# A change to a kernel

A Trainium2 kernel in Tile. Each change is traced through the code before it is run; then its result is given, and at the end why.

## The inputs

From the reference program:

~~~python
D_MODEL = 2048
BATCH = 1
SEQ = 512
DEPTH = 1
CHUNK = 64
PLE_DIM = 256
EPS = 1e-6
RET_HEADS = 8
RET_HEAD_DIM = 128
RET_WIDTH = RET_HEADS * RET_HEAD_DIM
ROPE_THETA = 10000.0
SSM_WIDTH = 1024
SSM_GROUP_SIZE = 16
SSM_GROUPS = SSM_WIDTH // SSM_GROUP_SIZE
SSM_STATE = 64
DT_MIN = 1e-3
DT_MAX = 1e-1
IN_COLS = 4 * RET_WIDTH + SSM_WIDTH
N_EXPERT_GROUPS = 4
EXPERTS_PER_GROUP = 8
N_EXPERTS = N_EXPERT_GROUPS * EXPERTS_PER_GROUP
TOP_K_INNER = 2
D_EXPERT = 512
MOE_BLOCK = 128
kernel_name = 'hybrid_retention_s5_hmoe_block'
~~~

The reference program's inputs, by name, type and shape:

~~~text
x: float32 [1, 512, 2048]
p: float32 [1, 1, 512, 256]
norm_mix: float32 [1, 2048]
w_in: float32 [1, 2048, 5120]
ret_gn_w: float32 [1, 1024]
ssm_lam_re: float32 [1, 64, 64]
ssm_lam_im: float32 [1, 64, 64]
ssm_log_dt: float32 [1, 64]
ssm_b_re: float32 [1, 64, 64, 16]
ssm_b_im: float32 [1, 64, 64, 16]
ssm_c_re: float32 [1, 64, 16, 64]
ssm_c_im: float32 [1, 64, 16, 64]
ssm_d: float32 [1, 1024]
w_glu: float32 [1, 1024, 1024]
w_branch_a: float32 [1, 1024, 2048]
w_branch_b: float32 [1, 1024, 2048]
w_merge: float32 [1, 2048, 4096]
w_out: float32 [1, 2048, 2048]
norm_ffn: float32 [1, 2048]
w_router_group: float32 [1, 2048, 4]
b_router_group: float32 [1, 4]
w_router_expert: float32 [1, 2048, 32]
b_router_expert: float32 [1, 32]
w_exp_gate: float32 [1, 32, 2048, 512]
w_exp_up: float32 [1, 32, 2048, 512]
w_exp_down: float32 [1, 32, 512, 2048]
norm_ple: float32 [1, 2048]
w_ple_gate: float32 [1, 2048, 2048]
w_ple: float32 [1, 256, 2048]
norm_f: float32 [2048]
~~~

## The kernel

This version passes the check below. Parts that the changes do not touch are left out, as marked.

~~~python
import math
from contextlib import ExitStack
import numpy as np
import concourse.bass as bass
import concourse.tile as tile
from concourse import mybir
from concourse._compat import with_exitstack
FT = mybir.dt.float32
FR = mybir.dt.float32r
BF = mybir.dt.bfloat16
I32 = mybir.dt.int32
AF = mybir.ActivationFunctionType
OP = mybir.AluOpType
PSUM = bass.MemoryType.PSUM
DRAM = bass.MemoryType.DRAM
T, D = 512, 2048
H, DH = 8, 128
G, P, C = 64, 64, 16
NJ = G // 2
L = 4
NCH = T // L
BP = 4
W = 1024
EPS = 1e-6
CAP = 64
E, F = 32, 512
PW_LRE, PW_LIM, PW_LDT = 0, NJ, 2 * NJ
PW_BRE = 3 * NJ
PW_BIM = PW_BRE + NJ * C
PW_CRE = PW_BIM + NJ * C
PW_CIM = PW_CRE + NJ * C
PW_D = PW_CIM + NJ * C
PW_N = PW_D + NJ
@with_exitstack
def kernel_body(ctx, tc, A, out, dbg=None, upto=99):
    nc = tc.nc
    V, S, GP, PE = nc.vector, nc.scalar, nc.gpsimd, nc.tensor
    const = ctx.enter_context(tc.tile_pool(name="const", bufs=1))
    wpool = tc.alloc_tile_pool(name="wpool", bufs=2)
    acc_pool = ctx.enter_context(tc.tile_pool(name="acc", bufs=4, space=PSUM))
    ps_pool = ctx.enter_context(tc.tile_pool(name="ps", bufs=4, space=PSUM))
    dram = ctx.enter_context(tc.tile_pool(name="dram", bufs=1, space=DRAM))
    def ps(name="ps"):
        return ps_pool.tile([128, 512], FT, name=name, tag="ps")
    def tap(name, ap):
        if dbg is not None and name in dbg:
            GP.dma_start(dbg[name], ap)
    tbl_d = dram.tile([(E + 2 * T // CAP) * CAP, 4], FT, name="tbl_d")
    NT_ = (E * CAP + 2 * T) // 128
    tini = const.tile([128, NT_, 4], FT, name="tini")
# ... lines 51 to 53 left out
    def split(src, hi, lo):
        S.activation(hi, src, AF.Copy)
        V.tensor_sub(lo, src, hi.bitcast(FT))
    def load_w(pool, w, q, c0, pri=4000, bufs=None, rows=None, parts=False):
        with tc.high_priority(offset=pri):
            wh = pool.tile([128, 4, 512], FR, name="wh", tag="wh", bufs=bufs)
            wl = pool.tile([128, 4, 512], FR, name="wl", tag="wl", bufs=bufs)
            st = pool.tile([128, 4, 512], FT, name="wst", tag="wst")
            wv = w[q * 512:(q + 1) * 512, c0:c0 + 512].rearrange("(k p) c -> p k c", p=128)
            if not parts:
                nc.sync.dma_start(st, wv)
            if parts:
                def part(k):
                    nc.sync.dma_start(st[:, k], wv[:, k])
                    split(st[:, k], wh[:, k], wl[:, k])
                return wh, wl, part
            if rows is None:
                split(st, wh, wl)
            else:
                for k in range(4):
                    sc = rows[:, q * 4 + k:q * 4 + k + 1]
                    S.activation(wh[:, k, :], st[:, k, :], AF.Copy, scale=sc)
                    V.scalar_tensor_tensor(wl[:, k, :], st[:, k, :], sc, wh[:, k, :].bitcast(FT),
                                           op0=OP.mult, op1=OP.subtract)
        return wh, wl
    def products(acc, i, wt, a, mode, start, stop):
        hi, lo = a
        wh, wl = wt
        for k in range(4):
            first, last = start and k == 0, stop and k == 3
            if mode == "feat":
                s0, s1 = (t[:, k, i * 128:(i + 1) * 128] for t in (wh, wl))
                m0, m1 = hi[:, k, :], lo[:, k, :]
            else:
                if mode == "tok":
                    s0, s1 = (t[:, k, i * 128:(i + 1) * 128] for t in (hi, lo))
                else:
                    s0, s1 = (t.rearrange("p k (n s) -> p k s n", s=L)[:, k, i, :] for t in (hi, lo))
                m0, m1 = wh[:, k, :], wl[:, k, :]
            PE.matmul(acc, s0, m0, start=first, stop=False)
            PE.matmul(acc, s0, m1, start=False, stop=False)
            PE.matmul(acc, s1, m0, start=False, stop=last)
    def dense(w, k_rows, c0, act, mode, evac, pool=None, pre=None, bufs=None, rows=None):
        accs = [acc_pool.tile([128, 512], FT, name=f"acc{i}", tag="acc") for i in range(4)]
        nq = k_rows // 512
        for q in range(nq):
            wt = pre[q] if pre else load_w(pool or wpool, w, q, c0, bufs=bufs, rows=rows)
            for i in range(4):
                products(accs[i], i, wt, act[q], mode, q == 0, q == nq - 1)
        with tc.high_priority(offset=4000):
            for i in range(4):
                evac(i, accs[i])
    x_d, xT_d = A["x"], A["xT"]
    nmix = const.tile([128, 16], FT, name="nmix")
    nc.sync.dma_start(nmix, A["norm_mix"])
    eps_c = const.tile([128, 1], FT, name="eps_c")
    V.memset(eps_c, EPS)
    rs_n = const.tile([128, L], FT, name="rs_n")
    rs_t = const.tile([128, 4], FT, name="rs_t")
    rs_dram = dram.tile([T], FT, name="rs_dram")
    def rstd(dst, ss, n):
        S.activation(dst, ss, AF.Sqrt, bias=eps_c, scale=1.0 / n)
        V.reciprocal(dst, dst)
    hpool = tc.alloc_tile_pool(name="hpool", bufs=1)
    gpool = tc.alloc_tile_pool(name="gpool", bufs=2)
    rsb = gpool.tile([128, T], FT, name="rsb", bufs=1)
    s5p = tc.alloc_tile_pool(name="s5p", bufs=1)
    x0 = tc.alloc_tile_pool(name="x0", bufs=4)
    hT, wu = [], []
    ss_n = const.tile([128, L], FT, name="ss_n")
    def sum_squares(s):
        xs = x0.tile([128, D], FT, name="xs", tag="xs", bufs=2)
        nc.sync.dma_start(xs, x_d.rearrange("(n s) d -> n s d", s=L)[:, s, :])
        if s % 2:
            S.activation(xs, xs, AF.Square, accum_out=ss_n[:, s:s + 1])
        else:
            V.scalar_tensor_tensor(xs, xs, 1.0, xs, op0=OP.mult, op1=OP.mult, accum_out=ss_n[:, s:s + 1])
    for q in range(4):
        st = x0.tile([128, 4, 512], FT, name="xst", tag="xst")
        if q:
            nc.sync.dma_start(st, xT_d[q * 512:(q + 1) * 512, :].rearrange("(k p) t -> p k t", p=128))
        else:
            w0 = load_w(wpool, A["w_in"], 0, 4096, pri=0, parts=True)
        hi = hpool.tile([128, 4, 512], FR, name=f"hTh{q}")
        lo = hpool.tile([128, 4, 512], FR, name=f"hTl{q}")
# ... lines 139 to 146 left out
        hT.append((hi, lo))
        wu.append(load_w(wpool, A["w_in"], q, 4096, pri=0) if q else w0[:2])
        if q in (1, 2):
            sum_squares(2 * q - 2)
            sum_squares(2 * q - 1)
    ident = const.tile([128, 128], FT, name="ident")
    nc.sync.dma_start(ident, A["c_ident"])
    par = s5p.tile([128, PW_N], FT, name="par")
# ... lines 155 to 160 left out
    s5 = tc.alloc_tile_pool(name="s5", bufs=1, reuse_waits="tile")
    u = s5.tile([128, G, L, C], FT, name="u")
    def t2k(shape, name):
        return s5.tile(shape, FT, name=name, tag="t2k", bufs=6)
    for cb in range(2):
        def ev_u(i, p, cb=cb):
            S.activation(u[:, cb * 32:(cb + 1) * 32, i, :], p.rearrange("p (g c) -> p g c", c=C), AF.Copy,
                         scale=rs_n[:, i:i + 1])
        dense(A["w_in"], D, 4096 + cb * 512, hT, "ssm", ev_u, pre=None if cb else wu)
    tap("u", u)
    emask = s5p.tile([128, 2, C], FT, name="emask")
    nc.sync.dma_start(emask, A["c_emask"])
    NS = 24
    sm = s5p.tile([128, NS, NJ], FT, name="sm")
    X = V
    def r(i):
        return sm[:, i, :]
    def tt(o, a, b, op):
        X.tensor_tensor(o, a, b, op=op)
    def ts(o, a, s1, s2, o0, o1):
        X.tensor_scalar(o, a, s1, s2, op0=o0, op1=o1)
    MAG = 12582912.0
# ... lines 183 to 200 left out
    def horner(o, z, cf):
        ts(o, z, cf[0], cf[1], OP.mult, OP.add)
        for c in cf[2:]:
            tt(o, o, z, OP.mult)
            ts(o, o, c, 0.0, OP.add, OP.add)
# ... lines 206 to 238 left out
    lp = s5p.tile([128, 3, NJ, L + 1], FT, name="lp")
# ... lines 240 to 286 left out
    def bc(a):
        return a[:, :, None].to_broadcast([128, NJ, C])
    bt = [t2k([128, NJ, C], f"bt{i}") for i in range(4)]
    tt(bt[0], b_re, bc(fr), OP.mult)
# ... lines 291 to 296 left out
    shm = s5.tile([128, L - 1, 128], FT, name="shm")
    nc.sync.dma_start(shm, A["c_shift"])
    NB = NJ // BP
    wb = [s5.tile([128, BP, 2, L, C], FT, name=f"wb{i}") for i in range(2)]
    m3 = s5.tile([128, BP, 2, L, C], FT, name="m3")
    cbk = [s5.tile([128, BP, 2, C], FT, name=f"cbk{i}") for i in range(2)]
    for t in wb + cbk:
        GP.memset(t, 0.0)
    xst = s5.tile([128, NCH + 1, 2, NJ], FT, name="xst")
    GP.memset(xst[:, 0], 0.0)
    def halves(dst, a, b, op, eng=V):
        for g in range(2):
            q = slice(g * 64, (g + 1) * 64)
            eng.tensor_tensor(dst[q, :, g], a[q], b[q], op=op)
    mt = [s5.tile([128, BP, L, C], FT, name=f"mt{i}") for i in range(2)]
    sh4 = [128, BP, L, C]
    for b in range(NB):
        j0 = b * BP
        js = slice(j0, j0 + BP)
        def cc(a):
            return a[:, js, None, :].to_broadcast(sh4)
        def lrev(i):
            return lprev[:, i, js, :, None].to_broadcast(sh4)
        if b == 0:
            lprev = s5.tile([128, 2, NJ, L], FT, name="lprev")
# ... lines 322 to 339 left out
        kt_ = s5.tile([128, 128], FT, name="kt_")
# ... lines 341 to 343 left out
        k3 = s5.tile([128, BP, 2, C], FT, name="k3", tag="k3", bufs=2)
# ... lines 345 to 376 left out
        py = ps("py")
# ... lines 378 to 383 left out
    ar = s5.tile([128, 2, NJ], FT, name="ar")
    ai = s5.tile([128, 2, NJ], FT, name="ai")
# ... lines 386 to 389 left out
    st1 = s5.tile([128, 2, NJ], FT, name="st1")
    st2 = s5.tile([128, 2, NJ], FT, name="st2")
# ... lines 392 to 397 left out
    yT_d = dram.tile([8, 128, T], FT, name="yT_d")
    def add_cross(b):
        j0 = b * BP
        js = slice(j0, j0 + BP)
        def cc(a):
            return a[:, js, None, :].to_broadcast(sh4)
        def lpo(i):
            return lp[:, i, js, 1:L + 1, None].to_broadcast(sh4)
        V.tensor_tensor(mt[0], lpo(0), cc(c_re), op=OP.mult)
        V.tensor_tensor(mt[1], lpo(1), cc(c_im), op=OP.mult)
# ... lines 408 to 412 left out
        py = ps("py")
# ... lines 414 to 426 left out
        V.tensor_tensor(yf, yf, gt, op=OP.mult)
        return yf
    def put_y(b, yf):
        pT = ps("pT")
        for t in range(L):
            PE.transpose(pT[:, t * 128:(t + 1) * 128], yf[:, t * 128:(t + 1) * 128], ident)
        yT = t2k([128, NCH, L], "yT")
        S.activation(yT.rearrange("p n t -> p t n"), pT.rearrange("p (t n) -> p t n", t=L), AF.Copy)
        nc.sync.dma_start(yT_d[b], yT.rearrange("p n t -> p (n t)"))
    gates_d = dram.tile([32, 128, T], FT, name="gates_d")
    def gate_block(cb):
        def ev_g(i, p):
            g = gpool.tile([128, 512], FT, name="gt", tag="gt")
            V.tensor_tensor(g, p, rsb, op=OP.mult)
            S.activation(g, g, AF.Sigmoid)
            nc.sync.dma_start(gates_d[cb * 4 + i], g)
        dense(A["w_merge"], D, cb * 512, hT, "feat", ev_g)
# ... lines 444 to 451 left out
    for b in range(4, 8):
        put_y(b, yfs[b - 4])
    if dbg is not None and "ys5" in dbg:
        GP.dma_start(dbg["ys5"], yT_d)
    s5.release()
    s5p.release()
    gate_block(7)
    ys_d = dram.tile([8, 128, T], FT, name="ys_d")
    glu = tc.alloc_tile_pool(name="glu", bufs=2, reuse_waits="tile")
    yT, yTs = [], []
    for q in range(2):
        t = glu.tile([128, 4, 512], FT, name=f"yTf{q}", bufs=1)
        nc.sync.dma_start(t, yT_d[4 * q:4 * q + 4].rearrange("k p t -> p k t"))
        hi = glu.tile([128, 4, 512], FR, name=f"yTh{q}", bufs=1)
        lo = glu.tile([128, 4, 512], FR, name=f"yTl{q}", bufs=1)
# ... lines 467 to 469 left out
    for cb in range(2):
        def ev_glu(i, p, cb=cb):
            g = glu.tile([128, 512], FT, name="gl", tag="gl")
            S.activation(g, p, AF.Sigmoid)
            V.tensor_tensor(g, g, yT[cb][:, i, :], op=OP.mult)
            nc.sync.dma_start(ys_d[cb * 4 + i], g)
        dense(A["w_glu"], W, cb * 512, yTs, "feat", ev_glu)
    glu.release()
    if dbg is not None and "gates" in dbg:
        GP.dma_start(dbg["gates"], gates_d)
    gpool.release()
    ypool = tc.alloc_tile_pool(name="ypool", bufs=1, side="right", reuse_waits="tile")
    rpool = tc.alloc_tile_pool(name="rpool", bufs=2, reuse_waits="tile")
    yr_d = dram.tile([8, 128, T], FT, name="yr_d")
    gnw = rpool.tile([128, H], FT, name="gnw", bufs=1)
    nc.sync.dma_start(gnw, A["ret_gn_w"])
    rope = rpool.tile([128, 2, 4, 64], FT, name="rope", bufs=1)
# ... lines 487 to 489 left out
    for hb in range(2):
        qk = []
        for which in range(2):
            dst = rpool.tile([128, 4, 512], FT, name=f"qkT{which}", bufs=1)
            def ev_qk(i, p, which=which, dst=dst):
# ... lines 495 to 497 left out
                r0 = rpool.tile([128, 4, 2, 64], FT, name="r0")
                r1 = rpool.tile([128, 4, 2, 64], FT, name="r1", bufs=1)
# ... lines 500 to 508 left out
                S.activation(dst[:, :, i * 128:(i + 1) * 128], pt.rearrange("p (h x) -> p h x", h=4), AF.Copy,
                             scale=1.0 if which == 0 else DH ** -0.5)
            dense(A["w_in"], D, which * W + hb * 512, hT, "tok", ev_qk)
            qk.append(dst)
        v = rpool.tile([128, 4, 512], FT, name="v", bufs=1)
        def ev_v(i, p, v=v):
            S.activation(v[:, i, :], p, AF.Copy, scale=rs_t[:, i:i + 1])
        dense(A["w_in"], D, 2 * W + hb * 512, hT, "tok", ev_v)
        y = rpool.tile([128, 4, 512], FT, name="yr", bufs=1)
        for h in range(4):
            hh = hb * 4 + h
            dec = rpool.tile([128, 512], FT, name="dec")
            nc.sync.dma_start(dec, A["c_decay"][hh])
            sts = []
            for kt in range(4):
                n = T - kt * 128
                pst = ps("pst")
                PE.matmul(pst[:, :n], qk[1][:, h, kt * 128:(kt + 1) * 128], qk[0][:, h, kt * 128:],
                          start=True, stop=True)
                sm_ = rpool.tile([128, n], FT, name=f"sc{kt}", bufs=1)
                V.tensor_tensor(sm_, pst[:, :n], dec[:, :n], op=OP.mult)
                sts.append(sm_)
            py = ps("py")
            for qt in range(4):
                for kt in range(qt + 1):
                    o = (qt - kt) * 128
                    PE.matmul(py[:, qt * 128:(qt + 1) * 128], sts[kt][:, o:o + 128],
                              v[:, kt, h * 128:(h + 1) * 128], start=kt == 0, stop=kt == qt)
            for qt in range(4):
                bs = rpool.tile([128, 6], FT, name="bs", bufs=4)
                mv = rpool.tile([128, 2], FT, name="mv", bufs=4)
                V.bn_stats(bs, py[:, qt * 128:(qt + 1) * 128])
                V.bn_aggr(mv, bs)
                sd = rpool.tile([128, 1], FT, name="sd", bufs=4)
# ... lines 543 to 546 left out
        def ev_gg(i, p, y=y):
            sg = rpool.tile([128, 512], FT, name="sg", tag="sg")
            S.activation(sg, p, AF.Sigmoid, scale=rs_t[:, i:i + 1])
            V.scalar_tensor_tensor(sg, p, rs_t[:, i:i + 1], sg, op0=OP.mult, op1=OP.mult)
            GP.tensor_tensor(y[:, i, :], y[:, i, :], sg, op=OP.mult)
        dense(A["w_in"], D, 3 * W + hb * 512, hT, "tok", ev_gg)
        tap(f"yr{hb}", y)
        for h in range(4):
# ... lines 555 to 557 left out
            t = rpool.tile([128, 512], FT, name="yrT", tag="sg")
# ... lines 559 to 562 left out
    mpool = tc.alloc_tile_pool(name="mpool", bufs=1, reuse_waits="tile")
    bpool = tc.alloc_tile_pool(name="bpool", bufs=2, reuse_waits="tile")
    def a8(name, tag):
        return mpool.tile([128, 4, 512], FR, name=name, tag=tag)
# ... lines 567 to 571 left out
    mb[3] = bpool.tile([128, 4, 512], FT, name="mb3", bufs=1)
    for br, (src, wname, g0) in enumerate(((ys_d, "w_branch_b", 16), (yr_d, "w_branch_a", 0))):
        act = []
        for q in range(2):
            with tc.high_priority(offset=4000):
                t = wpool.tile([128, 4, 512], FT, name="yl", tag="wst")
                nc.sync.dma_start(t, src[4 * q:4 * q + 4].rearrange("k p t -> p k t"))
                if br == 0:
                    hi, lo = (ypool.tile([128, 4, 512], FR, name=f"y{n}{q}") for n in "hl")
                else:
                    hi, lo = (bpool.tile([128, 4, 512], FR, name=f"y{n}{q}", bufs=1) for n in "hl")
                split(t, hi, lo)
            act.append((hi, lo))
        for cb in range(4):
            if br:
                mT.append([(m0h, m0l), (m1h, m1l)][cb] if cb < 2 else
                          (m2h, a8("m2l", "a0")) if cb == 2 else (a8("m3h", "a1"), a8("m3l", "a2")))
            def ev_b(i, p, cb=cb, br=br, g0=g0):
                g = bpool.tile([128, 512], FT, name="g")
                nc.sync.dma_start(g, gates_d[g0 + cb * 4 + i])
                if br == 0:
                    V.tensor_tensor(mb[cb][:, i, :], p, g, op=OP.mult)
                else:
                    V.tensor_tensor(g, p, g, op=OP.mult)
                    V.tensor_tensor(g, g, mb[cb][:, i, :], op=OP.add)
                    split(g, mT[cb][0][:, i, :], mT[cb][1][:, i, :])
            dense(A[wname], W, cb * 512, act, "feat", ev_b)
    bpool.release()
    ypool.release()
    x2pool = tc.alloc_tile_pool(name="x2pool", bufs=1, side="right", reuse_waits="tile")
    rt = tc.alloc_tile_pool(name="rt", bufs=1, side="right", reuse_waits="tile")
    x2 = [x2pool.tile([128, D], FT, name=f"x2{i}") for i in range(4)]
    for i in range(4):
        nc.sync.dma_start(x2[i], A["x"][i * 128:(i + 1) * 128, :])
    x1pool = tc.alloc_tile_pool(name="x1pool", bufs=1, side="right", reuse_waits="tile")
    x1_d = dram.tile([T, D], FT, name="x1_d")
    xb = [[x1pool.tile([128, D], BF, name=f"xb{n}{i}") for n in range(3)] for i in range(4)]
    rs2 = const.tile([128, 4], FT, name="rs2")
    opool = tc.alloc_tile_pool(name="opool", bufs=2, reuse_waits="tile")
    nffn = const.tile([128, 16], FT, name="nffn")
    nc.sync.dma_start(nffn, A["norm_ffn"])
    wr = x1pool.tile([128, 16, 64], FT, name="wr", bufs=1)
    GP.memset(wr[:, :, 36:], 0.0)
    nc.sync.dma_start(wr[:, :, :36], A["w_router"])
    GP.tensor_tensor(wr[:, :, :36], wr[:, :, :36], nffn[:, :, None].to_broadcast([128, 16, 36]), op=OP.mult)
    br_ = x1pool.tile([128, 36], FT, name="br", bufs=1)
    nc.sync.dma_start(br_, bass.AP(tensor=A["b_router"].tensor, offset=A["b_router"].offset, ap=[[0, 128], [1, 36]]))
    cst = rt.tile([128, 210], FT, name="cst")
    nc.sync.dma_start(cst, A["c_route"])
    ltri = x1pool.tile([128, 2, 128], BF, name="ltri")
    GP.dma_start(ltri, A["c_tri"])
    ss2 = x1pool.tile([128, 4, 4], FT, name="ss2", bufs=1)
    lg = x1pool.tile([128, 512], FT, name="lg", bufs=1)
    def parts3(i, sl, r1):
        xn = x2[i][:, sl]
        b0_, b1_, b2_ = (t[:, sl] for t in xb[i])
        S.activation(b0_, xn, AF.Copy)
        V.tensor_sub(r1, xn, b0_)
        S.activation(b1_, r1, AF.Copy)
        V.tensor_sub(b2_, r1, b1_)
    for cb in range(4):
        sl = slice(cb * 512, (cb + 1) * 512)
        def ev_o(i, p, cb=cb, sl=sl):
            xn = x2[i][:, sl]
            V.tensor_tensor(xn, p, xn, op=OP.add)
            S.dma_start(x1_d[i * 128:(i + 1) * 128, sl], xn)
            S.activation(xb[i][2][:, sl], xn, AF.Square, accum_out=ss2[:, i, cb:cb + 1])
            if cb < 3:
                parts3(i, sl, opool.tile([128, 512], FT, name="r1", tag="xt"))
        dense(A["w_out"], D, cb * 512, mT, "tok", ev_o)
        pl = ps("pl")
        for d in range(4):
            pt = ps("pt")
            for i in range(4):
                PE.transpose(pt[:, i * 128:(i + 1) * 128], x2[i][:, cb * 512 + d * 128:cb * 512 + (d + 1) * 128], ident)
            xt = opool.tile([128, 512], FT, name="xt", tag="xt")
            (S.activation(xt, pt, AF.Copy) if d % 2 else V.tensor_copy(xt, pt))
            o = (d % 2) * 64
            PE.matmul(pl[o:o + 64, :], wr[:, cb * 4 + d, :], xt, start=d < 2, stop=d >= 2)
        if cb == 0:
            V.tensor_copy(lg, pl)
        else:
            V.tensor_tensor(lg, pl, lg, op=OP.add)
    if dbg is not None and "x1" in dbg:
        GP.dma_start(dbg["x1"], x1_d)
    V.tensor_reduce(rs2, ss2, axis=mybir.AxisListType.X, op=OP.add)
    rstd(rs2, rs2, D)
    opool.release()
    mpool.release()
    wpool.release()
    mo4 = tc.alloc_tile_pool(name="mo4", bufs=1, reuse_waits="tile")
    mw = tc.alloc_tile_pool(name="mw", bufs=1, reuse_waits="tile")
    mo = tc.alloc_tile_pool(name="mo", bufs=2, reuse_waits="tile")
    def xtile(shape, name):
        return mo4.tile(shape, FT, name=name, tag="xg", bufs=2)
    def ytiles():
        return [mtile().bitcast(FR) for n in "hl"]
    io512 = mo.tile([128, T], FT, name="io512", bufs=1)
    wg_a, wu_a, wd_a = A["w_exp_gate"], A["w_exp_up"], A["w_exp_down"]
    def mtile():
        return mw.tile([128, 2048], FT, name="mw", tag="mw", bufs=11)
    def load_expert(wg, wu, wd):
        gu, dn = [], []
        for q in range(8):
            t = mtile().rearrange("p (k w f) -> p k w f", k=2, w=2)
            for n, w in enumerate((wg, wu)):
                nc.sync.dma_start(t[:, :, n, :], w[q * 256:(q + 1) * 256, :].rearrange("(k p) f -> p k f", p=128))
            gu.append(t)
        for q in range(4):
            t = mtile()
            nc.sync.dma_start(t, wd[q * 128:(q + 1) * 128, :])
            dn.append(t)
        return gu, dn
    with tc.high_priority(offset=8000):
        first = load_expert(wg_a[0], wu_a[0], wd_a[0])
    nc.sync.dma_start(io512, A["c_iota"])
    rtmp = tc.alloc_tile_pool(name="rtmp", bufs=1, reuse_waits="tile")
    def rtile(shape, name, dt=FT, pool=None, tag="", bufs=1):
        return (pool or rtmp).tile(shape, dt, name=name, tag=tag or name, bufs=bufs)
    X4, E8 = [128, 4, 4], [128, 4, 8]
    rev4, rev8 = cst[:, 0:4], cst[:, 4:12]
    e64 = cst[:, 12:44]
    io64 = cst[:, 44:108]
    tokc = cst[:, 109:113]
    io16 = cst[:, 113:129]
    one32 = cst[:, 129:161]
    pl = ps("pl")
    plv = pl.rearrange("p (a e) -> p a e", e=128)
    for i in range(4):
        PE.transpose(plv[:, i, :], lg[:, i * 128:(i + 1) * 128], ident)
    lt = rtile([128, 4, 36], "lt")
    lt2 = rtile([128, 4, 36], "lt2")
    V.tensor_copy(lt2, plv[:, :, 64:100])
    V.tensor_tensor(lt, plv[:, :, 0:36], lt2, op=OP.add)
    V.tensor_tensor(lt, lt, rs2[:, :, None].to_broadcast([128, 4, 36]), op=OP.mult)
    V.tensor_tensor(lt, lt, br_[:, None, :].to_broadcast([128, 4, 36]), op=OP.add)
    if dbg is not None and "lt" in dbg:
        GP.dma_start(dbg["lt"], lt)
    gl = lt[:, :, 0:4]
    el = lt[:, :, 4:36].rearrange("p a (g e) -> p a g e", g=4)
    m4 = rtile([128, 4], "m4")
    tg = rtile(X4, "tg")
    ohg = rtile(X4, "ohg")
    gw = rtile([128, 4], "gw")
    def bcl(a, n):
        return a[:, :, None].to_broadcast([128, 4, n])
    def amax(o, a, op=OP.max):
        V.tensor_reduce(o, a, axis=mybir.AxisListType.X, op=op)
    def first_max(oh, a, mx, rev, tmp, n):
        revb = rev[:, None, :].to_broadcast([128, 4, n])
        amax(mx, a)
        V.tensor_tensor(tmp, a, bcl(mx, n), op=OP.is_equal)
        V.tensor_tensor(tmp, tmp, revb, op=OP.mult)
        cm = rtile([128, 4], "cm")
        amax(cm, tmp)
        V.tensor_tensor(oh, revb, bcl(cm, n), op=OP.is_equal)
    first_max(ohg, gl, m4, rev4, tg, 4)
    eg = rtile([128, 4, 4, 8], "eg")
    es = rtile(E8, "es")
    V.tensor_tensor(eg, el, ohg[:, :, :, None].to_broadcast([128, 4, 4, 8]), op=OP.mult)
    amax(es, eg.rearrange("p a g e -> p a e g"), OP.add)
    t8 = rtile(E8, "t8")
    oh = [rtile(E8, f"oh{k}") for k in range(2)]
    mk = [rtile([128, 4], f"mk{k}") for k in range(2)]
    first_max(oh[0], es, mk[0], rev8, t8, 8)
    V.scalar_tensor_tensor(es, oh[0], -3.0e38, es, op0=OP.mult, op1=OP.add)
    first_max(oh[1], es, mk[1], rev8, t8, 8)
    ak = [rtile([128, 4, 4, 8], f"ak{k}") for k in range(2)]
    for k in range(2):
        V.tensor_tensor(ak[k], ohg[:, :, :, None].to_broadcast([128, 4, 4, 8]),
                        oh[k][:, :, None, :].to_broadcast([128, 4, 4, 8]), op=OP.mult)
    av_ = rtile([128, 4, E], "av_", BF)
    akf = [a.rearrange("p a g e -> p a (g e)") for a in ak]
    V.tensor_tensor(av_, akf[0], akf[1], op=OP.add)
    def dispatch_ids(pr):
        ohd = mo.tile([128, 4, 2, CAP], BF, name="ohd")
        ins = V.tensor_tensor(ohd, pm[:, :, pr * 2:pr * 2 + 2, None].to_broadcast([128, 4, 2, CAP]),
                        io64[:, None, None, :CAP].to_broadcast([128, 4, 2, CAP]), op=OP.is_equal)
        return ohd, xtile([128, 16, 2 * CAP], "xg"), ins.ins
    def dispatch_part(ohd, xg, _, d4):
        px = ps("px")
        for d in range(4):
            c0 = (d4 * 4 + d) * 128
            for i in range(4):
                for n in range(3):
                    PE.matmul(px[:, d * 128:(d + 1) * 128], xb[i][n][:, c0:c0 + 128],
                              ohd[:, i].rearrange("p e s -> p (e s)"),
                              start=i == 0 and n == 0, stop=i == 3 and n == 2)
        V.tensor_tensor(xg[:, d4 * 4:d4 * 4 + 4], px.rearrange("p (d s) -> p d s", d=4),
                        nffn[:, d4 * 4:d4 * 4 + 4, None].to_broadcast([128, 4, 2 * CAP]), op=OP.mult)
    pp = ps("pp")
    ppv = pp[:, :5 * E].rearrange("p (a e) -> p a e", e=E)
    for i in range(5):
        for i2 in range(min(i + 1, 4)):
            PE.matmul(ppv[:, i, :], ltri[:, 0 if i2 == i else 1, :], av_[:, i2, :],
                      start=i2 == 0, stop=i2 == min(i, 3))
    pos = rtile([128, 5, E], "pos")
    V.tensor_copy(pos, ppv)
    pm = rtile([128, 4, E], "pm", pool=rt)
    V.tensor_scalar(pm, pos[:, 0:4, :], 1.0, None, op0=OP.add)
    V.tensor_tensor(pm, pm, av_, op=OP.mult)
    V.tensor_scalar(pm, pm, -1.0, None, op0=OP.add)
    disp = dispatch_ids(0)
    with tc.issue_after(disp[2]):
        V.tensor_tensor(tg, gl, bcl(m4, 4), op=OP.subtract)
        S.activation(tg, tg, AF.Exp)
# ... lines 778 to 792 left out
        MAG = 12582912.0
# ... lines 794 to 817 left out
            last_idx = V.tensor_tensor(idx[:, :, k], r_, sl4[:, 0, :], op=OP.add)
            for i in range(4):
                s_ = GP.indirect_dma_start(
                    out=tbl_rows, out_offset=bass.IndirectOffsetOnAxis(ap=idx[:, i, k:k + 1], axis=0),
                    in_=rec[:, i, k, :], in_offset=None)
                for o_ in scats:
                    tc.declare_no_dep(s_.ins, o_.ins, reason="rows of different slots")
                scats.append(s_)
        with tc.issue_after(last_idx.ins):
            r1 = x1pool.tile([128, 2, 512], FT, name="r1", tag="wr")
            for i in range(4):
                parts3(i, slice(3 * 512, 4 * 512), r1[:, i % 2])
        NOV = 2 * T // CAP
        ebf = rtile([128, NOV, E], "ebf", pool=x1pool, tag="lg")
        V.tensor_tensor(ebf, oe[:, None, :].to_broadcast([128, NOV, E]),
                        io16[:, :NOV, None].to_broadcast([128, NOV, E]) if NOV <= 16 else
                        io64[:, :NOV, None].to_broadcast([128, NOV, E]), op=OP.is_le)
        ebs = rtile([128, NOV], "ebs")
        V.tensor_reduce(ebs, ebf, axis=mybir.AxisListType.X, op=OP.add)
        V.tensor_scalar(ebs, ebs, float(E - 1), None, op0=OP.min)
        ctl = rtile([128, NOV + 1], "ctl", I32, rt)
        V.tensor_copy(ctl[:, :NOV], ebs)
        V.tensor_copy(ctl[:, NOV:], oe[:, E - 1:E])
        ctl_d = dram.tile([1, NOV + 1], I32, name="ctl_d")
        S.dma_start(ctl_d, ctl[0:1, :])
    tb = rtile([128, E, 4], "tb", pool=rt)
    tview = tbl_d[0:E * CAP, :].rearrange("(e s) f -> s e f", s=CAP)
    for hf in range(2):
        S.dma_start(tb[hf * 64:hf * 64 + CAP], tview)
    tk = rtile([128, 2, E // 2], "tk", pool=rt)
    for g in range(2):
        q = slice(g * 64, (g + 1) * 64)
        for v in range(2):
            GP.tensor_copy(tk[q, v, :], tb[q, (g + v) % 2::2, 0])
    rtmp.release()
    mo2 = tc.alloc_tile_pool(name="mo2", bufs=1, reuse_waits="tile")
    def expert(wts, xg, wcol, rcol, ys, swap):
        gu, dn = wts
        pg = acc_pool.tile([128, 512], FT, name="pg", tag="acc")
        for kt in range(16):
            xk = xg(kt)
            for hf in range(2):
                PE.matmul(pg[hf * 64:(hf + 1) * 64, :], xk,
                          gu[kt // 2][:, kt % 2, :, hf * 256:(hf + 1) * 256], start=kt == 0, stop=kt == 15)
        sg = mo.tile([128, 256], FT, name="sg")
        S.activation(sg, pg[:, 0:256], AF.Sigmoid, scale=rcol)
        V.scalar_tensor_tensor(sg, pg[:, 0:256], rcol, sg, op0=OP.mult, op1=OP.mult)
        V.scalar_tensor_tensor(sg, pg[:, 256:512], rcol, sg, op0=OP.mult, op1=OP.mult)
        pt = ps("pt")
        for c in range(2):
            PE.transpose(pt[:, c * 128:(c + 1) * 128], sg[:, c * 128:(c + 1) * 128], ident)
        aT = mo.tile([128, 2, 128], FT, name="aT")
        V.tensor_copy(aT, pt[:, :256].rearrange("p (c x) -> p c x", c=2))
        pys = [acc_pool.tile([128, 512], FT, name="py", tag="acc") for _ in range(2)]
        for kc in range(4):
            next(side, None)
            for c2 in range(2):
                for ch in range(2):
                    c0 = (ch ^ swap) * 1024 + c2 * 512
                    PE.matmul(pys[c2][ch * 64:(ch + 1) * 64, :], aT[:, kc % 2, (kc // 2) * 64:(kc // 2 + 1) * 64],
                              dn[kc][:, c0:c0 + 512], start=kc == 0, stop=kc == 3)
        yh, yl = ys
        for c2 in range(2):
            for ch in range(2):
                q = slice(ch * 64, (ch + 1) * 64)
                c0 = (ch ^ swap) * 1024 + c2 * 512
                S.activation(yh[q, c0:c0 + 512], pys[c2][q], AF.Copy, scale=wcol[q])
                V.scalar_tensor_tensor(yl[q, c0:c0 + 512], pys[c2][q], wcol[q], yh[q, c0:c0 + 512].bitcast(FT),
                                       op0=OP.mult, op1=OP.subtract)
    def combine(ys, toks):
        oh = []
        for v in range(2):
            o = mo2.tile([128, T], FR, name="oht", tag="oht", bufs=2)
            V.tensor_scalar(o, io512, toks[v], None, op0=OP.is_equal)
            oh.append(o)
        for i in range(4):
            for cb in range(4):
                sl = slice(cb * 512, (cb + 1) * 512)
                pc = ps("pc")
                for n in range(2):
                    PE.matmul(pc, oh[cb // 2][:, i * 128:(i + 1) * 128], ys[n][:, sl], start=n == 0, stop=n == 1)
                V.tensor_tensor(x2[i][:, sl], pc, x2[i][:, sl], op=OP.add)
    wpg = A["w_ple_gate"]
    nple = const.tile([128, 16], FT, name="nple")
    nc.sync.dma_start(nple, A["norm_ple"])
    def gate_w(q, cb, slot, st=None):
        with tc.high_priority(offset=4000 if st is None else 0):
            if st is None:
                st = wp2.tile([128, 4, 512], FT, name="wst", tag="wst")
            nc.sync.dma_start(st, wpg[q * 512:(q + 1) * 512, cb * 512:(cb + 1) * 512]
                              .rearrange("(k p) c -> p k c", p=128))
            wh, wl = ((wp2 if slot else ple).tile([128, 4, 512], FR, name=f"w{c}{slot}", bufs=1) for c in "hl")
            for k in range(4):
                sc = nple[:, q * 4 + k:q * 4 + k + 1]
                S.activation(wh[:, k, :], st[:, k, :], AF.Copy, scale=sc)
                V.scalar_tensor_tensor(wl[:, k, :], st[:, k, :], sc, wh[:, k, :].bitcast(FT),
                                       op0=OP.mult, op1=OP.subtract)
        return wh, wl
    pw = wg0 = None
    side = iter(())
    def ple_side():
        nonlocal pw
        pw = ple.tile([128, 4, D], FT, name="pw")
        pT = ple.tile([128, 2, T], FT, name="pT")
        nc.sync.dma_start(pT, A["pT"].rearrange("(k p) t -> p k t", p=128))
        wp = []
        for k in range(2):
            wp.append(mtile())
            nc.sync.dma_start(wp[k], A["w_ple"][k * 128:(k + 1) * 128, :])
        def steps():
            for i in range(4):
                for cb in range(4):
                    sl = slice(cb * 512, (cb + 1) * 512)
                    a = ps("pw")
                    for k in range(2):
                        PE.matmul(a, pT[:, k, i * 128:(i + 1) * 128], wp[k][:, sl], start=k == 0, stop=k == 1)
                        yield
                    S.activation(pw[:, i, sl], a, AF.Copy)
        return steps()
    for pr in range(E // 2):
        xg = disp[1]
        nxt = disp
        ys = ytiles()
        for e in range(2):
            ee = pr * 2 + e
            if ee == E - 1:
                wg0 = gate_w(0, 0, 0, mtile().rearrange("p (k c) -> p k c", k=4))
            wts = load_expert(wg_a[ee], wu_a[ee], wd_a[ee]) if ee else first
            def xcol(kt):
                if ee == 0 and kt % 4 == 0:
                    dispatch_part(*disp, kt // 4)
                if kt % 2 == 0:
                    next(side, None)
                return xg[:, kt, e * CAP:(e + 1) * CAP]
            expert(wts, xcol, tb[:, ee, 1:2], tb[:, ee, 2:3], ys, e)
            if e == 0 and pr + 1 < E // 2:
                nxt = dispatch_ids(pr + 1)
                for d4 in range(4):
                    dispatch_part(*nxt, d4)
            if ee == E - 4:
                x1pool.release()
                ple = tc.alloc_tile_pool(name="ple", bufs=1, side="right", reuse_waits="tile")
                side = ple_side()
        disp = nxt
        combine(ys, [tk[:, v, pr:pr + 1] for v in range(2)])
    nov = nc.values_load(ctl[0:1, NOV:NOV + 1], min_val=0, max_val=NOV,
                         skip_runtime_bounds_check_because="a count of blocks")
    with tc.For_i(0, nov, 1) as bi:
        ereg = nc.values_load(ctl_d[0:1, bass.ds(bi, 1)], engines=[mybir.EngineType.SP], min_val=0, max_val=E - 1,
                              skip_runtime_bounds_check_because="an expert's number, at most E - 1")
        tbo = mo.tile([128, 4], FT, name="tbo", bufs=1)
        for hf in range(2):
            nc.sync.dma_start(tbo[hf * 64:hf * 64 + CAP], tbl_d[bass.ds(bi * CAP + E * CAP, CAP), :])
        oi = mo.tile([128, 1], I32, name="oi", bufs=1)
        V.tensor_scalar(oi, tbo[:, 0:1], 0.0, None, op0=OP.max)
        tko = mo.tile([128, 2], FT, name="tko", bufs=1)
        V.memset(tko, -1.0)
        for g in range(2):
            V.tensor_copy(tko[g * 64:(g + 1) * 64, g:g + 1], tbo[g * 64:(g + 1) * 64, 0:1])
        xo = xtile([128, D], "xo")
        GP.indirect_dma_start(out=xo, out_offset=None, in_=x1_d,
                              in_offset=bass.IndirectOffsetOnAxis(ap=oi[:, 0:1], axis=0))
        xgo = xtile([128, 16, 128], "xgo")
        for d in range(16):
            px = ps("px")
            PE.transpose(px[:, :128], xo[:, d * 128:(d + 1) * 128], ident)
            V.tensor_scalar(xgo[:, d], px[:, :128], nffn[:, d:d + 1], None, op0=OP.mult)
        wts = load_expert(*(w[bass.ds(ereg, 1)].rearrange("o a b -> (o a) b") for w in (wg_a, wu_a, wd_a)))
        ys = ytiles()
        for y_ in ys:
            V.memset(y_.bitcast(FT), 0.0)
        expert(wts, lambda kt: xgo[:, kt, 0:64], tbo[:, 1:2], tbo[:, 2:3], ys, 0)
        combine(ys, [tko[:, v:v + 1] for v in range(2)])
    mo2.release()
    mo.release()
    mw.release()
    mo4.release()
    wp2 = tc.alloc_tile_pool(name="wp2", bufs=2, reuse_waits="tile")
    pool = tc.alloc_tile_pool(name="plw", bufs=2, reuse_waits="tile")
    h3 = [tuple(pool.tile([128, 4, 512], FR, name=f"h3{n}{q}", bufs=1) for n in "hl") for q in range(4)]
    ss3 = pool.tile([128, 4, 4], FT, name="ss3", bufs=1)
    ss4 = pool.tile([128, 4, 4], FT, name="ss4", bufs=1)
    half = pool.tile([128, 1], FT, name="half", bufs=1)
    V.memset(half, -0.5)
    def rstd4(name, ss, bufs):
        r_ = pool.tile([128, 1], FT, name=name, bufs=bufs)
        V.tensor_reduce(r_, ss, axis=mybir.AxisListType.X, op=OP.add)
        V.tensor_scalar(r_, r_, 1.0 / D, EPS, op0=OP.mult, op1=OP.add)
        GP.tensor_tensor(r_, r_, half, op=OP.pow)
        return r_
    nw = 1
    def next_w(q, cb, slot=None):
        nonlocal nw
        if slot is None:
            slot = nw % 3
            nw += 1
        return gate_w(q, cb, slot), slot
    pre = [wg0, next_w(1, 0)[0], next_w(2, 0)[0]]
    accs, rs3 = [], []
    for i in range(4):
        for q in range(4):
            pt = ps("pt")
            for k in range(4):
                c0 = (q * 4 + k) * 128
                PE.transpose(pt[:, k * 128:(k + 1) * 128], x2[i][:, c0:c0 + 128], ident)
            ptv = pt.rearrange("p (k t) -> p k t", k=4)
            split(ptv, h3[q][0][:, :, i * 128:(i + 1) * 128], h3[q][1][:, :, i * 128:(i + 1) * 128])
        acc = acc_pool.tile([128, 512], FT, name="accp", tag="acc")
        for q in range(3):
            products(acc, i, pre[q], h3[q], "tok", q == 0, False)
        accs.append(acc)
        for q in range(4):
            jk = pool.tile([128, 512], FT, name="jk", tag="sgp")
            S.activation(jk, x2[i][:, q * 512:(q + 1) * 512], AF.Square, accum_out=ss3[:, i, q:q + 1])
        rs3.append(rstd4(f"rs3{i}", ss3[:, i], 1))
    pre.append(next_w(3, 0)[0])
    def fin(i):
        rs4 = rstd4("rs4", ss4[:, i], 2)
        for hf in range(2):
            hs = slice(hf * W, (hf + 1) * W)
            if hf:
                S.activation(x2[i][:, hs], x2[i][:, hs], AF.Copy, scale=rs4)
            else:
                V.tensor_scalar(x2[i][:, hs], x2[i][:, hs], rs4, None, op0=OP.mult)
            nc.sync.dma_start(out[i * 128:(i + 1) * 128, hs], x2[i][:, hs])
    for cb in range(4):
        sl = slice(cb * 512, (cb + 1) * 512)
        nf_ = pool.tile([128, 512], FT, name="nf_")
        nc.sync.dma_start(nf_, bass.AP(tensor=A["norm_f"].tensor, offset=A["norm_f"].offset + cb * 512,
                                       ap=[[0, 128], [1, 512]]))
        def ev_p(i, p):
            with tc.high_priority(offset=4000):
                sg = pool.tile([128, 512], FT, name="sgp", tag="sgp")
                S.activation(sg, p, AF.Sigmoid, scale=rs3[i])
                V.tensor_tensor(sg, sg, pw[:, i, sl], op=OP.mult)
                V.tensor_tensor(x2[i][:, sl], x2[i][:, sl], sg, op=OP.add)
                S.activation(sg, x2[i][:, sl], AF.Square, accum_out=ss4[:, i, cb:cb + 1])
                (V if cb == 3 else GP).tensor_tensor(x2[i][:, sl], x2[i][:, sl], nf_, op=OP.mult)
                if cb == 3:
                    fin(i)
        if cb == 0:
            for i in range(4):
                products(accs[i], i, pre[3], h3[3], "tok", False, True)
        elif cb < 3:
            accs = [acc_pool.tile([128, 512], FT, name="accp", tag="acc") for _ in range(4)]
            for q in range(4):
# ... lines 1064 to 1071 left out
        for i in range(4):
            acc = acc_pool.tile([128, 512], FT, name="accp", tag="acc")
            order = [0, 1, 2, 3] if i % 2 == 0 else [3, 2, 1, 0]
            for n, q in enumerate(order):
                if q not in have:
                    slot = have.pop(order[0])[1] if len(have) == 3 else None
                    have[q] = next_w(q, cb, slot)
                products(acc, i, have[q][0], h3[q], "tok", n == 0, n == 3)
# ... lines 1080 to 1085 left out
def host_arrays(inp):
# ... lines 1087 to 1095 left out
    def gp(a):
        return a[0].reshape(NJ, 2, P, -1).transpose(1, 2, 0, 3).reshape(128, -1)
    ldt = np.broadcast_to(inp["ssm_log_dt"][0].reshape(NJ, 2).T[:, None, :], (2, P, NJ)).reshape(128, NJ)
    cr, ci = (inp[k][0].transpose(0, 2, 1)[None] for k in ("ssm_c_re", "ssm_c_im"))
# ... lines 1100 to 1108 left out
    g["b_router"] = np.concatenate([inp["b_router_group"][0], inp["b_router_expert"][0]])
    return g
def constants():
    g = {}
# ... lines 1113 to 1147 left out
    g["c_decay"] = dec.astype(np.float32)
    return g
def kernel(**inputs):
    import concourse.bacc as _bacc
# ... lines 1152 to 1156 left out
    aps = {k: nc.dram_tensor(f"in_{k}_dram", a.shape, mybir.dt.from_np(a.dtype), kind="ExternalInput").ap()
           for k, a in arrays.items()}
    out = nc.dram_tensor("out_0_dram", (T, D), FT, kind="ExternalOutput").ap()
    with _tile.TileContext(nc) as tc:
        kernel_body(tc, aps, out)
    r = _run(nc, [{f"in_{k}_dram": a for k, a in arrays.items()}], core_ids=[0])
    return r.results[0]["out_0_dram"].reshape(1, T, D)
~~~

## The check

Each version is built for the chip and then run in the instruction-level simulator with its race detector on. The run must end, and the outputs must be finite and agree with the reference within bounds. A version can fail by a data race, a semaphore race, a deadlock, NaN or inf, wrong values, a read of memory that it has not written, or a refusal by the build. The simulator fills memory that was never written with NaN and refuses most reads of bytes that still belong to an earlier tile. Tile gives a tile its slot at its first write; tiles of one tag take their slots in the order in which the code first writes them, while other ready work may be reordered; a deadlock over slots is found when the kernel is built. The race detector takes semaphore waits and drains, with what follows from them, as order. Queue order serves between TensorE's matmuls and transposes, except in the row-tile case below; on another engine it does not order a compute instruction's write after an earlier compute instruction's read, whatever the distance. It also counts as data races, when nothing orders them, two engines on one PSUM bank and 32-partition quadrant, reads included; two matmuls from different row tiles of one tiling mode into one bank and quadrant; and two Pool instructions in which different Q7 cores both read or both write the same 16 partitions, the cores being counted from each operand's start partition. A wait on an engine's compute instruction covers its earlier compute instructions. Most reads of SBUF or PSUM bytes last written under another tensor's name are refused, padding included.

## Change 1, to the kernel above

~~~diff
--- before.py
+++ after.py
@@ -670,9 +670,11 @@
     wg_a, wu_a, wd_a = A["w_exp_gate"], A["w_exp_up"], A["w_exp_down"]
     def mtile():
         return mw.tile([128, 2048], FT, name="mw", tag="mw", bufs=11)
-    def load_expert(wg, wu, wd):
+    def load_expert(wg, wu, wd, between=None):
         gu, dn = [], []
         for q in range(8):
+            if q == 4 and between is not None:
+                between()
             t = mtile().rearrange("p (k w f) -> p k w f", k=2, w=2)
             for n, w in enumerate((wg, wu)):
                 nc.sync.dma_start(t[:, :, n, :], w[q * 256:(q + 1) * 256, :].rearrange("(k p) f -> p k f", p=128))
@@ -916,7 +918,7 @@
     pw = wg0 = None
     side = iter(())
     def ple_side():
-        nonlocal pw
+        nonlocal pw, side
         pw = ple.tile([128, 4, D], FT, name="pw")
         pT = ple.tile([128, 2, T], FT, name="pT")
         nc.sync.dma_start(pT, A["pT"].rearrange("(k p) t -> p k t", p=128))
@@ -933,7 +935,7 @@
                         PE.matmul(a, pT[:, k, i * 128:(i + 1) * 128], wp[k][:, sl], start=k == 0, stop=k == 1)
                         yield
                     S.activation(pw[:, i, sl], a, AF.Copy)
-        return steps()
+        side = steps()
     for pr in range(E // 2):
         xg = disp[1]
         nxt = disp
@@ -942,11 +944,11 @@
             ee = pr * 2 + e
             if ee == E - 1:
                 wg0 = gate_w(0, 0, 0, mtile().rearrange("p (k c) -> p k c", k=4))
-            wts = load_expert(wg_a[ee], wu_a[ee], wd_a[ee]) if ee else first
+            wts = load_expert(wg_a[ee], wu_a[ee], wd_a[ee], ple_side if ee == E - 3 else None) if ee else first
             def xcol(kt):
                 if ee == 0 and kt % 4 == 0:
                     dispatch_part(*disp, kt // 4)
-                if kt % 2 == 0:
+                if kt % 2 == 0 and (ee != E - 3 or kt >= 8):
                     next(side, None)
                 return xg[:, kt, e * CAP:(e + 1) * CAP]
             expert(wts, xcol, tb[:, ee, 1:2], tb[:, ee, 2:3], ys, e)
@@ -957,7 +959,6 @@
             if ee == E - 4:
                 x1pool.release()
                 ple = tc.alloc_tile_pool(name="ple", bufs=1, side="right", reuse_waits="tile")
-                side = ple_side()
         disp = nxt
         combine(ys, [tk[:, v, pr:pr + 1] for v in range(2)])
     nov = nc.values_load(ctl[0:1, NOV:NOV + 1], min_val=0, max_val=NOV,
~~~

### Trace

1. The diff, hunk by hunk.
- `load_expert` gains `between`, called before the fifth gate/up tile (`q == 4`). It touches the tile order of tag `mw` (`bufs=11`).
- `ple_side` declares `side` nonlocal and sets `side = steps()` instead of returning it. It touches `pw`, `pT` (pool `ple`), `wp[0..1]` (tag `mw`) and the PSUM tag `ps`.
- `ple_side` is passed as `between` at `ee == E - 3` = 29.
- `xcol` skips `next(side, None)` for `kt < 8` at ee 29.
- The call `side = ple_side()` after expert 28 is removed.

2. Python binding. Is `ple` defined when `ple_side` runs? `ple = tc.alloc_tile_pool(...)` runs at the end of ee 28 (pr 14, e 0), and the load of ee 29 follows it. `side` is assigned in `kernel_body` before the def, so `nonlocal` is legal. `expert` and `xcol` read it as a closure variable and see the new generator.

3. Step count. The generator yields after each matmul: 4 × 4 × 2 = 32 yields. The final `S.activation(pw[:, i, sl], a, AF.Copy)` for i = 3, cb = 3 runs only on call 33.
- Calls per expert: `xcol` at even kt gives 8, and the down loop `for kc in range(4): next(side, None)` gives 4.
- Before the change: ee 29, 30, 31 give 12 × 3 = 36 calls.
- After: ee 29 has kt = 8, 10, 12, 14 plus 4 = 8 calls. Ee 30 and ee 31 have 12 each. The total is 32.
- Inside the Python loop, call 33 is missing. After 32 calls the generator stands at the yield behind the matmul i = 3, cb = 3, k = 1.

4. Is there a later call? The body of `with tc.For_i(0, nov, 1)` calls `expert(wts, lambda kt: xgo[:, kt, 0:64], ...)`. The lambda does not step `side`, but the down loop of `expert` does. Its first `next(side, None)` at kc = 0 is call 33. The copy into `pw[:, 3, 1536:2048]` is therefore emitted inside the dynamic loop body, and it reads tile `a` (tag `ps`), which was written outside the loop.

5. Slot order of tag `mw`, pair 14. First writes, by the code:
- ee 28: gu0..7, dn0..3, then `yh`, `yl` (first written at the end of `expert`).
- ee 29: gu0..3, wp0, wp1, gu4..7, dn0..3.
Holders when wp is written: yh, yl, gu0..3, wp0, wp1 = 8. Then gu4..6 make 11. gu7 needs a release, and gu0 frees after kt 0 and 1, whose inputs are present. The first side matmul sits at kt 8, and wp is ahead of gu4 in tag order, so it is loaded by then.
Pair 15, ee 30: wp0 and wp1 are held. The old ys free after `combine`, and the new ys are written after the down matmuls. With dn0..3, wp and ys the count is 8 of 11.
Ee 31: `wg0`'s staging tile frees after its split. ys 2 + wp 2 + staging 1 leaves 6 for streaming gu and dn tiles, which are each consumed in order. No cycle forms on `mw`.

6. Slot order of tag `ps` (`bufs=4`) in the unrolled part. Calls 1 to 8 in ee 29 cover 4 groups. Call 8 leaves group 4's tile waiting for its copy, emitted at call 9 (ee 30, kt 0). Between them in the code, `combine` can cycle its 16 `pc` tiles through the other 3 slots. Each `pc` is released by `V.tensor_tensor(x2[i][:, sl], pc, ...)`, which does not depend on the side copy, so it proceeds. At calls 4 and 16 (kt 14), a finished group is held across `pt`, so two slots are in use. Each group keeps `start=k == 0, stop=k == 1` in its own tile and bank, so no other `start` clears its bits.

7. Tag `ps` across the loop. The last `a` stays live from ee 31, kc 3, through the final `combine` and into the loop body. The body allocates 16 `px` tiles before the copy. Each is freed by its `V.tensor_scalar`, so three slots suffice for them, then for `pt` and the `pc` tiles. Does a tile live across the loop boundary block the build? `tbo`-style tiles are local, but `x2`, `ident` and `io512` are outer tiles read in the body, so outer reads as such are legal. For a pool-tagged PSUM tile released by a reader inside a loop, the Trainium skill does not say. If the slot is held until the loop ends, 3 slots remain, and that matches the need above. If the slot were reused within the body, a second trip would read another tile's bytes.

8. How many trips? `nov` is loaded from `ctl[0:1, NOV:NOV + 1]`, which is `oe[:, E - 1:E]`, the count of overflow blocks. The lines forming `oe` (778 to 817) are left out. Routed slots: T × 2 = 1024 over E = 32 experts, a mean of 32 against `CAP = 64`. An expert overflows only at twice the mean load. With an even random router the spread is about √32 ≈ 5.7, so 64 is over five deviations away. An uneven router widens that spread, but zero trips is the likelier case. The input draw is not printed.

9. Zero trips. The copy never executes, and `pw[:, 3, 1536:2048]` has no other writer: `ple_side` writes `pw` only through that activation. The reader is `V.tensor_tensor(sg, sg, pw[:, i, sl], op=OP.mult)` in `ev_p` at cb = 3, i = 3. Which bytes are there? Pool `ple` is allocated with `side="right"` just after `x1pool.release()`, and `x1pool` was also on the right side. `pw` is the first tile, 4 × 2048 × 4 = 32 KiB per partition. `x1pool` held 12 `xb` tiles of 4 KiB = 48 KiB, plus `wr`, `lg` and others. Bytes 30 to 32 KiB of `pw` thus fall on space written under `xb` or sibling names. The check refuses most reads of bytes last written under another tensor's name, so this read likely stops the run before a NaN could spread.

10. One or more trips. The copy runs on the first trip, and `pw` is complete before `ev_p`. Further trips repeat the same copy from the held bank. On this path the version could pass, subject to step 7.

11. Remaining places. The `pT` and `wp` DMAs are unchanged in shape and have only moved between gu3 and gu4 on the sync queue. Tile gates the side matmuls on them. The removed line carried no wait of its own. Space does not change.

12. Weighing. The certain fact is 32 calls against 33 needed, which moves the last write of `pw` into a loop whose trip count is most likely zero. Ranked by likelihood: first, the refused read of `pw[:, 3, 1536:2048]` in `ev_p`, which still holds `x1pool` data. Second, a build-time deadlock or refusal over the `ps` tile held into the loop, which would come earlier but rests on unstated builder behaviour. Third, a read of memory that it has not written, if those bytes were never written. A pass needs overflow blocks. The forecast is a read of memory that still holds another tile's data.

Verdict before the run: it reads memory that it has not written, or goes out of bounds (chance of passing: 12 in 100).

### Result

The version read memory that it had not written, or went out of bounds.

~~~text
RuntimeError: Attempt to read data for sbuf tensor pw_16655 (id: 1327) accessed memory that's potentially conflicting with
  - xb22_8154 (line 608, id: 701)
~~~

## Trying a fix

Steps 3, 4 and 9 found this: the message's tensor `pw_16655` holds bytes last written as `xb22_8154`, because call 33 falls in the dynamic loop. A repair must supply that call before `nov` is loaded; there it leaves the delayed start at `kt >= 8` alone.

~~~diff
--- before.py
+++ after.py
@@ -962,4 +962,5 @@
         disp = nxt
         combine(ys, [tk[:, v, pr:pr + 1] for v in range(2)])
+    next(side, None)
     nov = nc.values_load(ctl[0:1, NOV:NOV + 1], min_val=0, max_val=NOV,
                          skip_runtime_bounds_check_because="a count of blocks")
~~~

The added call emits the last activation outside the loop, so all 16 blocks of `pw` are written whatever the trip count, and the loop's own calls find the generator exhausted. One `ps` slot may stay held through the final `combine`, leaving at least three for its `pc` tiles. The failing version held it even longer and still built, so a slot deadlock is unlikely. The remaining risk is a fault behind the refused read, at the moved loads. Chance of passing: 91 in 100.

The patched version passed the check.

The run confirms that completing `pw` outside the loop removes the refused read. The patched version was not run on a chip. The patch cures the fault, adds no order beyond need and gives up nothing of the change. "must supply that call before `nov` is loaded" is too narrow: before `tc.For_i` is enough, and `kt >= 6` would also bring the 33rd call, at the cost of part of the delay; neither was run.

## Why change 1 failed

The rule that decides the case comes from the check: most reads of SBUF or PSUM bytes last written under another tensor's name are refused. Before the change, 3 × 12 = 36 calls protected the last block, since call 33 fell at kc 0 of expert 31, inside the unrolled part.

The message names no reader; it is likely the multiply in `ev_p` at i = 3, cb = 3. By the code, a chip would be harmed too: with no trip, stale `xb22` bytes enter tokens 384 to 511 (not run).

The trace in hindsight. Steps 3, 4 and 9 decided it. Step 7 has a slip: the last `a` is first written at call 31, so it is live from kc 2 of expert 31, not from kc 3. Step 6 names calls 4 and 16 and leaves out call 28, at kt 14 of expert 31, where a finished group is held across `pt` in the same way. The outcome depends on neither.

Step 8 rested on the left-out lines that form `oe` and on a guess about an even router. The message fits zero trips without printing `nov`. Step 9 inferred the overlap from the pool sides, and the message confirms it.

The doubt of step 7 is settled for the build, which accepted the `ps` tile read inside the loop. The patched version has no such read, because its copy is emitted before the loop. The path of step 10, with one or more trips, is not shown by any run.

To carry over. When a change drops or delays calls that step a generator of interleaved instructions, count the calls against the yields plus one for the code after the last yield. Then check whether the finishing call lands inside a loop that may run zero trips.
